# A change to a kernel

A Trainium2 kernel in Tile. Each change is traced through the code before it is run; then its result is given, and at the end why.

## The inputs

From the reference program:

~~~python
D_MODEL = 1024
BATCH = 1
SEQ = 1024
DEPTH = 1
N_HEADS = 8
HEAD_DIM = 64
ATTN_WIDTH = N_HEADS * HEAD_DIM
CONV_WIDTH = D_MODEL // 2
CONV_K = 3
FFN_CONV_K = 3
D_FF = 2816
Q_BLOCK = 128
N_MOD = 6
RMS_EPS = 1e-6
NEG_INF = -1e30
IN_SPLITS = [CONV_WIDTH, CONV_WIDTH, CONV_WIDTH,
             ATTN_WIDTH, ATTN_WIDTH, ATTN_WIDTH,
             N_HEADS,
             D_MODEL, D_MODEL]
IN_WIDTH = sum(IN_SPLITS)
IN_OFFSETS = list(np.cumsum(IN_SPLITS)[:-1])
kernel_name = "hybrid_shortconv_fox_convffn_adaln"
_drawn_inputs = setup_inputs
def setup_inputs(seed: int = 0) -> dict:
    key = jax.random.key(seed)
    ks = jax.random.split(key, 17)
    L = DEPTH
    def nrm(k, shape, s):
        return jax.random.normal(k, shape, jnp.float32) * s
    return {
        "x": nrm(ks[0], (BATCH, SEQ, D_MODEL), 1.0),
        "c": nrm(ks[1], (BATCH, D_MODEL), 1.0),
        "w_ada": nrm(ks[2], (L, D_MODEL, N_MOD * D_MODEL), 0.5 * D_MODEL ** -0.5),
        "b_ada": nrm(ks[3], (L, N_MOD * D_MODEL), 0.02),
        "norm1_g": 1.0 + nrm(ks[4], (L, D_MODEL), 0.02),
        "w_in": nrm(ks[5], (L, D_MODEL, IN_WIDTH), D_MODEL ** -0.5),
        "b_f": 3.0 + nrm(ks[6], (L, N_HEADS), 0.5),
        "conv_a_w": nrm(ks[7], (L, CONV_K, CONV_WIDTH), CONV_K ** -0.5),
        "q_norm_g": 1.0 + nrm(ks[8], (L, HEAD_DIM), 0.02),
        "k_norm_g": 1.0 + nrm(ks[9], (L, HEAD_DIM), 0.02),
        "w_branch_a": nrm(ks[10], (L, CONV_WIDTH, D_MODEL), CONV_WIDTH ** -0.5),
        "w_branch_b": nrm(ks[11], (L, ATTN_WIDTH, D_MODEL), ATTN_WIDTH ** -0.5),
        "w_out": nrm(ks[12], (L, D_MODEL, D_MODEL), D_MODEL ** -0.5),
        "norm2_g": 1.0 + nrm(ks[13], (L, D_MODEL), 0.02),
        "w_up": nrm(ks[14], (L, D_MODEL, 2 * D_FF), D_MODEL ** -0.5),
        "conv_ffn_w": nrm(ks[15], (L, FFN_CONV_K, 2 * D_FF), FFN_CONV_K ** -0.5),
        "w_down": nrm(ks[16], (L, D_FF, D_MODEL), D_FF ** -0.5),
    }
def setup_inputs(seed=0):
    import zlib
    import numpy as np
    out = dict(_drawn_inputs(seed))
    spreads = {}
    factors = {'norm1_g': 7.598,
     'b_f': 35.102,
     'q_norm_g': 64.0,
     'k_norm_g': 64.0,
     'norm2_g': 64.0,
     'w_branch_b': 3.641}
    for name, (base, spread) in spreads.items():
        noise = np.random.default_rng([zlib.crc32(name.encode()), seed]).standard_normal(out[name].shape)
        drawn = base * np.exp(spread * noise) if base else spread * noise
        out[name] = __import__('jax').numpy.asarray(drawn.astype(out[name].dtype))
    for name, factor in factors.items():
        out[name] = (out[name] * factor).astype(out[name].dtype)
    return out
~~~

## The kernel

This version passes the check below. Parts that the changes do not touch are left out, as marked.

~~~python
from contextlib import ExitStack
import concourse.bass as bass
import concourse.tile as tile
from concourse import mybir
from concourse.masks import make_identity
from concourse._compat import with_exitstack
F32 = mybir.dt.float32
F32R = mybir.dt.float32r
AF = mybir.ActivationFunctionType
ALU = mybir.AluOpType
AX = mybir.AxisListType
PSUM = bass.MemoryType.PSUM
DRAM = bass.MemoryType.DRAM
P = 128
S = 1024
D = 1024
NT = S // P
ND = D // P
NH = 8
HD = 64
CW = 512
DFF = 2816
NF = DFF // P
EPS = 1e-6
BIG = 1e30
O_CB, O_CC, O_CV, O_Q, O_K, O_V, O_GA, O_GB = 0, 512, 1024, 1536, 2048, 2560, 3080, 4104
@with_exitstack
def tile_hybrid_block(
# ... lines 29 to 43 left out
    norm2_g: bass.AP,
    w_up: bass.AP,
    conv_ffn_w: bass.AP,
    w_down: bass.AP,
    out: bass.AP,
):
    nc = tc.nc
    tensor, vector, scalar, gpsimd, sync = nc.tensor, nc.vector, nc.scalar, nc.gpsimd, nc.sync
    mm = tensor.matmul
    def f32(ap):
        return ap.bitcast(F32)
    cp = ctx.enter_context(tc.tile_pool(name="consts", bufs=1, side="left", reuse_waits="tile"))
    wp = ctx.enter_context(tc.tile_pool(name="weights", bufs=1, side="left", reuse_waits="tile"))
    dp = ctx.enter_context(tc.tile_pool(name="scratch", bufs=1, space=DRAM))
    def wfetch(src, n, m):
        ws = wp.tile([P, 1040], F32, tag="ws", name="ws", bufs=3)
        sync.dma_start(ws[:, : n * m].rearrange("p (n m) -> p n m", n=n), src)
        return ws, n, m
    def wsplit(fetched, eng=vector, pool=None):
        ws, n, m = fetched
        nb = 2 if pool is not None else 4
        wh = (pool or wp).tile([P, 1040], F32R, tag="wh", name="wh", bufs=nb)
        wl = (pool or wp).tile([P, 1040], F32R, tag="wl", name="wl", bufs=nb)
        scalar.activation(wh[:, : n * m], ws[:, : n * m], AF.Copy)
        eng.tensor_tensor(out=wl[:, : n * m], in0=ws[:, : n * m], in1=f32(wh[:, : n * m]), op=ALU.subtract)
        return tuple(t[:, : n * m].rearrange("p (n m) -> p n m", n=n) for t in (wh, wl))
    def wload(src, n, m):
        return wsplit(wfetch(src, n, m))
    def kview(w, c0, m):
        return w[:, c0 : c0 + m].rearrange("(k p) m -> p k m", p=P)
    def mac(acc, wh, wl, xh, xl, halves, start, stop):
        n = 512
        terms = ((wh, xh), (wh, xl), (wl, xh))
        for t, (w, xx) in enumerate(terms):
            for hf in halves:
                sl = slice(hf * n, hf * n + n)
                mm(acc[:, sl], w, xx[:, sl], start=start and t == 0, stop=stop and t == 2)
    ident = cp.tile([P, P], F32, name="ident")
    make_identity(nc, ident)
    ones = cp.tile([P, P], F32, name="ones")
    gpsimd.memset(ones, 1.0)
    upper = cp.tile([P, P], F32, name="upper")
    gpsimd.memset(upper, 1.0)
    gpsimd.affine_select(out=upper, in_=upper, pattern=[[1, P]], compare_op=ALU.is_ge, fill=0.0,
                         base=0, channel_multiplier=-1)
    tri = cp.tile([P, P], F32, name="tri")
    gpsimd.memset(tri, 0.0)
    gpsimd.affine_select(out=tri, in_=tri, pattern=[[-1, P]], compare_op=ALU.is_ge, fill=BIG,
                         base=0, channel_multiplier=1)
    epst = cp.tile([P, 1], F32, name="epst")
    gpsimd.memset(epst, EPS)
    mod = cp.tile([P, 48], F32, name="mod")
    a1 = cp.tile([P, ND], F32, name="a1")
    b1 = cp.tile([P, ND], F32, name="b1")
    a2 = cp.tile([P, ND], F32, name="a2")
    cT = cp.tile([P, ND], F32, name="cT")
    vT = cp.tile([P, 80], F32, name="vT")
    cwT = cp.tile([P, 3, 2 * NF], F32, name="cwT")
    qg = cp.tile([P, 1], F32, name="qg")
    kg = cp.tile([P, 1], F32, name="kg")
    bfb = cp.tile([P, NH], F32, name="bfb")
    ya_d = dp.tile([P, 2, 4, S], F32R, name="ya_d")
    q_d = dp.tile([2, 4, P, S], F32R, name="q_d")
    k_d = dp.tile([2, 4, P, S], F32R, name="k_d")
    v_d = dp.tile([S, NH, P], F32R, name="v_d")
    F_d = dp.tile([NH, NT, P], F32, name="F_d")
    g_d = dp.tile([2, ND, P, S], F32, name="g_d")
    yaw_d = dp.tile([ND, P, S], F32, name="yaw_d")
    psA = ExitStack()
    ps = psA.enter_context(tc.tile_pool(name="psA", bufs=1, space=PSUM, reuse_waits="tile"))
    hS = ExitStack()
    hp = hS.enter_context(tc.tile_pool(name="h", bufs=1, side="left", reuse_waits="tile"))
    hH = hp.tile([P, ND, S], F32R, name="hH")
    hL = hp.tile([P, ND, S], F32R, name="hL")
    def acc_tile(nm):
        return ps.tile([P, S], F32, tag="acc", name=nm, bufs=3)
    def aux_tile(nm):
        return ps.tile([P, 512], F32, tag="aux", name=nm, bufs=2)
    def newton_rsqrt(pool, v, n, nm, root_of=None):
        s = pool.tile([P, n], F32, tag="nr_s", name=nm + "s", bufs=2)
        y = pool.tile([P, n], F32, tag="nr_y", name=nm + "y", bufs=2)
        t = pool.tile([P, n], F32, tag="nr_t", name=nm + "t", bufs=2)
        r = pool.tile([P, n], F32, tag="nr_r", name=nm + "r", bufs=2)
        if root_of:
            scalar.activation(s, root_of[0], AF.Sqrt, scale=root_of[1], bias=epst)
        else:
            scalar.activation(s, v, AF.Sqrt)
        vector.reciprocal(y, s)
# ... lines 132 to 136 left out
    w0p = adaS.enter_context(tc.tile_pool(name="w0", bufs=1, side="right", reuse_waits="tile"))
    ap = adaS.enter_context(tc.tile_pool(name="ada", bufs=1, side="right", reuse_waits="tile"))
    headS = ExitStack()
    xp = headS.enter_context(tc.tile_pool(name="head", bufs=1, side="right", reuse_waits="tile"))
    def rows_in(srcs, nm):
        st = ap.tile([P, P], F32, tag="rows", name=nm, bufs=2)
        o = 0
        for s in srcs:
            scalar.dma_start(st[o : o + s.shape[0], :], s)
            o += s.shape[0]
        return st, o
    def rows_T(rows, nm):
        st, n = rows
        pt = aux_tile(nm + "p")
        tensor.transpose(pt[:, :n], st[:n, :], ident[:n, :n])
        return pt[:, :n]
    def rview(v):
        return v[0].rearrange("(n p) -> n p", p=P)
    def in_fetch(c0):
        return wfetch(kview(w_in[0], c0, P), 8, P)
    def in_tile(c0):
        return wsplit(in_fetch(c0))
    def ada_load(blocks, nm):
        wa = ap.tile([P, 2, 8, P], F32, tag="wa", name="wa" + nm, bufs=3)
        for i, b in enumerate(blocks):
            sync.dma_start(wa[:, i], kview(w_ada[0], b * P, P))
        return wa
    def ada_mul(wa, nm, ks=range(ND), acc=None):
        if acc is None:
            acc = ap.tile([P, 2, P], F32, tag="waacc", name="wc" + nm, bufs=2)
        for k in ks:
            if k == 0:
                vector.tensor_scalar(out=acc, in0=wa[:, :, 0, :], scalar1=cT[:, 0:1], scalar2=None, op0=ALU.mult)
                continue
            vector.scalar_tensor_tensor(out=acc, in0=wa[:, :, k, :], scalar=cT[:, k : k + 1], in1=acc,
                                        op0=ALU.mult, op1=ALU.add)
        return acc
    def ada_sum(acc, nm):
        pm = aux_tile("pm" + nm)
        for i in range(2):
            mm(pm[:, i : i + 1], acc[:, i, :], ones[:, 0:1], start=True, stop=True)
        return pm
# ... lines 179 to 184 left out
    def x_load(j, xt=None):
        if xt is None:
            xt = xp.tile([P, D], F32, tag="xt", name="xt", bufs=5)
        xts.append(xt)
        sync.dma_start(xt, x[0, j * P : (j + 1) * P, :])
    for j in range(5):
        x_load(j)
    x56 = ap.tile([P, 2, 8, P], F32, tag="wa", name="x56", bufs=3)
# ... lines 193 to 199 left out
    a1b = cp.tile([P, ND], F32, name="a1b")
    vector.scalar_tensor_tensor(out=a1b, in0=bada[:, 8:16], scalar=1.0, in1=n1g, op0=ALU.add, op1=ALU.mult)
    cols = lambda i: [o + i * P for o in (O_CC, O_CV, O_CB)]
    xhT = xp.tile([P, ND, S], F32, name="xhT")
    ms = xp.tile([P, NT], F32, name="ms")
    ms2 = xp.tile([P, NT], F32, name="ms2")
    junk = acc_tile("junk")
    was, wc, wf0, ws0 = {}, {}, [], []
    def x_square(j):
        scalar.activation(junk, xts[j], AF.Square, accum_out=ms[:, j : j + 1])
    def x_scale(j):
        js = slice(j, j + 1)
        vector.tensor_scalar(out=ms2[:, js], in0=ms[:, js], scalar1=1.0 / D, scalar2=EPS, op0=ALU.mult, op1=ALU.add)
        r = newton_rsqrt(xp, ms2[:, js], 1, "r1", root_of=(ms[:, js], 1.0 / D))
        gpsimd.tensor_scalar(out=xts[j], in0=xts[j], scalar1=r, scalar2=0.0, op0=ALU.mult, op1=ALU.add)
    def x_turn(j):
        for g in range(2):
            pt = aux_tile("xTp")
            for i in range(4):
                dd = 4 * g + i
                tensor.transpose(pt[:, i * P : (i + 1) * P], xts[j][:, dd * P : (dd + 1) * P], ident)
            dst = xhT[:, 4 * g : 4 * g + 4, j * P : (j + 1) * P]
            src = pt.rearrange("p (a b) -> p a b", a=4)
            if g == 0:
                vector.tensor_copy(dst, src)
            else:
                scalar.activation(dst, src, AF.Copy)
# ... lines 227 to 244 left out
    def h_mod(dd, pm):
        scalar.activation(b1[:, dd : dd + 1], pm[:, 0:1], AF.Identity, bias=bada[:, dd : dd + 1])
        scalar.activation(a1[:, dd : dd + 1], pm[:, 1:2], AF.Identity, scale=n1g[:, dd : dd + 1],
                          bias=a1b[:, dd : dd + 1])
    def h_tile(dd):
        a, b = a1[:, dd : dd + 1], b1[:, dd : dd + 1]
        hf = xp.tile([P, S], F32, tag="xt", name="hf", bufs=5)
        scalar.activation(hH[:, dd, :], xhT[:, dd, :], AF.Identity, scale=a, bias=b)
        gpsimd.tensor_scalar(out=hf, in0=xhT[:, dd, :], scalar1=a, scalar2=b, op0=ALU.mult, op1=ALU.add)
        gpsimd.tensor_tensor(out=hL[:, dd, :], in0=hf, in1=f32(hH[:, dd, :]),
                                                     op=ALU.subtract)
# ... lines 256 to 261 left out
        xh, xl = hH[:, dd, :], hL[:, dd, :]
# ... lines 263 to 276 left out
    def conv_tile(i, accs):
        cc, cv, cb = accs
        ccs = yp.tile([P, S], F32, tag="ccs", name="ccs", bufs=1)
        scalar.activation(ccs, cc, AF.Copy)
        p = yp.tile([P, S], F32, tag="p", name="p", bufs=1)
        vector.tensor_tensor(out=p, in0=cv, in1=ccs, op=ALU.mult)
        y = yp.tile([P, S], F32, tag="y", name="y", bufs=1)
        scalar.activation(y, p, AF.Copy, scale=caw[:, 2, i : i + 1])
# ... lines 285 to 287 left out
        ya = yp.tile([P, S], F32, tag="ya", name="ya", bufs=1)
        vector.tensor_tensor(out=ya, in0=cb, in1=y, op=ALU.mult)
        yh = yp.tile([P, S], F32R, tag="yh", name="yh", bufs=2)
        yl = yp.tile([P, S], F32R, tag="yl", name="yl", bufs=2)
# ... lines 292 to 296 left out
    yp = adaS.enter_context(tc.tile_pool(name="conv", bufs=1, side="right", reuse_waits="tile"))
    conv_tile(0, acc0)
    for nm, dst, src, f in (("rq", qg, q_norm_g, -0.125), ("rk", kg, k_norm_g, 1.0)):
        st = ap.tile([P, P], F32, tag="rows", name=nm, bufs=2)
        for r in range(2):
            sync.dma_start(st[0:1, r * HD : (r + 1) * HD], src)
        pt = aux_tile(nm + "p")
# ... lines 304 to 309 left out
    def mod_rest(b):
        pm = ada_sum(ada_mul(ada_load((b, b + 1), f"m{b}"), f"m{b}"), f"m{b}")
        vector.tensor_tensor(out=mod[:, b : b + 2], in0=pm[:, 0:2], in1=bada[:, b : b + 2], op=ALU.add)
    rest = list(range(16, 48, 2))
    for i in range(1, 4):
        accs = []
# ... lines 316 to 322 left out
        for _ in range(6):
            if rest:
                mod_rest(rest.pop(0))
    t8 = ap.tile([P, ND], F32, name="t8")
    vector.tensor_scalar(out=t8, in0=mod[:, 32:40], scalar1=1.0, scalar2=None, op0=ALU.add)
    vector.tensor_tensor(out=a2, in0=t8, in1=n2g, op=ALU.mult)
    g1, b2, g2 = mod[:, 16:24], mod[:, 24:32], mod[:, 40:48]
    adaS.close()
    bS = ExitStack()
    bp = bS.enter_context(tc.tile_pool(name="qkv", bufs=1, side="right", reuse_waits="tile"))
    def gate_tile(g, e, accs, pool, w=None):
        wh, wl = w or in_tile((O_GA, O_GB)[g] + e * P)
# ... lines 335 to 341 left out
        for hf in range(2):
            gs = pool.tile([P, 512], F32, tag="gs", name="gs", bufs=2)
# ... lines 344 to 350 left out
    def tok_pass(c0, width, evac, ngates=0):
# ... lines 352 to 356 left out
        late = []
        w1 = width // nsub
        for j in range(NT):
            if nsub == 1:
                acc = ps.tile([P, 512], F32, tag="acc", name="tokacc", bufs=3)
# ... lines 362 to 376 left out
        for _ in range(ngates):
# ... lines 378 to 381 left out
    def qk_evac(dst, gain):
        def f(j, outs):
            q = bp.tile([P, 512], F32, tag="q", name="q", bufs=2)
            scalar.activation(q, outs[0], AF.Copy)
            sq = bp.tile([P, 512], F32, tag="sq", name="sq", bufs=2)
            scalar.activation(sq, q, AF.Square)
            ss = bp.tile([P, NH], F32, tag="ss", name="ss", bufs=2)
            vector.tensor_reduce(out=ss, in_=sq.rearrange("p (h d) -> p h d", h=NH), op=ALU.add, axis=AX.X)
            v = bp.tile([P, NH], F32, tag="sv", name="sv", bufs=2)
            vector.tensor_scalar(out=v, in0=ss, scalar1=1.0 / HD, scalar2=EPS, op0=ALU.mult, op1=ALU.add)
            r = newton_rsqrt(bp, v, NH, "rq")
            qn = bp.tile([P, 512], F32, tag="qn", name="qn", bufs=3)
            vector.tensor_tensor(out=qn.rearrange("p (h d) -> p h d", h=NH), in0=q.rearrange("p (h d) -> p h d", h=NH),
                                 in1=r.unsqueeze(2).to_broadcast([P, NH, HD]), op=ALU.mult)
            def turn():
                pt = aux_tile("qT")
                for i in range(4):
                    tensor.transpose(pt[:, i * P : (i + 1) * P], qn[:, i * P : (i + 1) * P], ident)
                qh = bp.tile([P, 4, P], F32R, tag="qh", name="qh", bufs=2)
                ql = bp.tile([P, 4, P], F32R, tag="ql", name="ql", bufs=2)
                ptv = pt.rearrange("p (a b) -> p a b", a=4)
                scalar.activation(qh, ptv, AF.Copy, scale=gain)
                vector.scalar_tensor_tensor(out=ql, in0=ptv, scalar=gain, in1=f32(qh), op0=ALU.mult,
                                            op1=ALU.subtract)
                js = slice(j * P, (j + 1) * P)
                gpsimd.dma_start(f32(dst[0])[:, :, js].rearrange("a p t -> p a t"), f32(qh))
                gpsimd.dma_start(f32(dst[1])[:, :, js].rearrange("a p t -> p a t"), f32(ql))
            return turn
        return f
    zf = bp.tile([P, NT, NH], F32, name="zf")
    def v_evac(j, outs):
        vt = bp.tile([P, NH, 2, HD], F32R, tag="vt", name="vt", bufs=2)
        vs = bp.tile([P, 520], F32, tag="vs", name="vs", bufs=2)
        for i in range(2):
            scalar.activation(vs[:, 260 * i : 260 * i + 260], outs[i], AF.Copy)
        vv = vs[:, :512].rearrange("p (h d) -> p h d", h=NH)
        scalar.activation(vt[:, :, 0, :], vv, AF.Copy)
        vector.tensor_tensor(out=vt[:, :, 1, :], in0=vv, in1=f32(vt[:, :, 0, :]), op=ALU.subtract)
        vector.tensor_tensor(out=zf[:, j, :], in0=vs[:, 512:520], in1=bfb, op=ALU.add)
        gpsimd.dma_start(f32(v_d[j * P : (j + 1) * P]), f32(vt.rearrange("p h a d -> p h (a d)")))
        return lambda: None
    tok_pass(O_V, 520, v_evac)
    def small(nm):
        return bp.tile([P, NT * NH], F32, name=nm)
    z = zf.rearrange("p a b -> p (a b)")
    nz, u, w, lw, m, num, den, rd, lp, lf = (small(n) for n in "nz u w lw m num den rd lp lf".split())
    vector.tensor_scalar(out=nz, in0=z, scalar1=-1.0, scalar2=None, op0=ALU.mult)
    vector.tensor_tensor(out=nz, in0=nz, in1=z, op=ALU.min)
    scalar.activation(u, nz, AF.Exp)
    vector.tensor_scalar(out=w, in0=u, scalar1=1.0, scalar2=None, op0=ALU.add)
# ... lines 432 to 451 left out
    pF = aux_tile("pF")
    tensor.transpose(pF[:64, :P], Fs, ident)
    FT = bp.tile([64, P], F32, name="FT")
    vector.tensor_copy(FT, pF[:64, :P])
    for j in range(NT):
        gpsimd.dma_start(F_d[:, j, :], FT[8 * j : 8 * j + 8, :])
    tok_pass(O_K, 512, qk_evac(k_d, kg))
    tok_pass(O_Q, 512, qk_evac(q_d, qg), 2)
    bS.close()
    psA.close()
    ybS = ExitStack()
    ybp = ybS.enter_context(tc.tile_pool(name="yb", bufs=1, side="right", reuse_waits="tile"))
    yb = ybp.tile([P, 4, S], F32, name="yb")
    cS = ExitStack()
    yap = cS.enter_context(tc.tile_pool(name="ya0", bufs=1, side="right", reuse_waits="tile"))
    at = cS.enter_context(tc.tile_pool(name="attn", bufs=1, side="right", reuse_waits="tile"))
    pc = cS.enter_context(tc.tile_pool(name="psC", bufs=1, space=PSUM, reuse_waits="tile"))
    yaS = ExitStack()
    def gacc():
        return pc.tile([P, 512], F32, tag="gacc", name="gacc", bufs=3)
    def ya_load(pool, hf):
        t = pool.tile([P, 2, 4, 512], F32R, name=f"ya{hf}")
        sync.dma_start(f32(t), f32(ya_d)[:, :, :, hf * 512 : hf * 512 + 512])
        return t
    def fillers():
        def ya_units():
            for _ in range(2):
                for e in range(0, ND, 2):
                    yield lambda e=e: wfetch(kview(w_branch_a[0], e * P, 256), 4, 256)
        fetch = [lambda g=g, e=e: in_fetch((O_GA, O_GB)[g] + e * P) for g, e in gates] + list(ya_units())
        nxt = [wsplit(f()) for f in fetch[:1]]
        fetch = fetch[1:]
        def unit():
            u = nxt.pop(0)
            if fetch:
                nxt.append(wsplit(fetch.pop(0)()))
            return u
# ... lines 489 to 495 left out
        ya1 = ya_load(yaS.enter_context(tc.tile_pool(name="ya1", bufs=1, side="left", reuse_waits="tile")), 1)
        for hf, ya in enumerate((ya0, ya1)):
            for e in range(ND):
# ... lines 499 to 507 left out
                gs = at.tile([P, 512], F32, tag="gs", name="gs", bufs=2)
# ... lines 509 to 511 left out
    fill = fillers()
    def filler(n=1):
        for _ in range(n):
            next(fill, None)
    def attn_load(h):
        pr, r0 = h // 2, HD * (h % 2)
        qHL = at.tile([P, S], F32R, tag="qHL", name="qHL", bufs=2)
        kHH = at.tile([P, S], F32R, tag="kHH", name="kHH", bufs=2)
        kLL = at.tile([P, S], F32R, tag="kLL", name="kLL", bufs=1)
        vh = at.tile([P, NT, P], F32R, tag="vh", name="vh", bufs=2)
        G = at.tile([P, S], F32, tag="G", name="G", bufs=1)
# ... lines 523 to 532 left out
    def attn_scores(i, ld):
        qHL, kHH, kLL, vh, G = ld
        n = (i + 1) * P
        sp = pc.tile([P, S], F32, tag="sp", name="sp", bufs=1)
        for t, kk in enumerate((kHH, kLL)):
# ... lines 538 to 541 left out
        dmask = at.tile([P, P], F32, tag="dm", name="dm", bufs=2)
        gpsimd.tensor_tensor(out=dmask, in0=G[:, i * P : (i + 1) * P], in1=tri, op=ALU.add)
        L = at.tile([P, S], F32, tag="L", name="L", bufs=4)
        m0 = at.tile([P, 1], F32, tag="m0", name="m0", bufs=2)
        lo = i * P
# ... lines 547 to 549 left out
        if i:
            m1 = at.tile([P, 1], F32, tag="m1", name="m1", bufs=2)
            vector.tensor_tensor_reduce(out=L[:, :lo], in0=sp[:, :lo], in1=G[:, :lo], scale=1.0, scalar=3e38,
                                        op0=ALU.add, op1=ALU.min, accum_out=m1)
            mn = at.tile([P, 1], F32, tag="mn", name="mn", bufs=2)
            vector.tensor_tensor(out=mn, in0=m0, in1=m1, op=ALU.min)
        sm = at.tile([P, 1], F32, tag="sm", name="sm", bufs=2)
        scalar.activation(L[:, :n], L[:, :n], AF.Exp, scale=-1.0, bias=mn, accum_out=sm)
        rs = at.tile([P, 1], F32, tag="rs", name="rs", bufs=2)
# ... lines 559 to 561 left out
    def attn_turn(b, ip, Ps):
        pt = pc.tile([P, 2, 2, P], F32, tag="pt", name="pt", bufs=2)
        th = at.tile([P, 2, 2, P], F32R, tag="th", name="th", bufs=2)
        tl = at.tile([P, 2, 2, P], F32R, tag="tl", name="tl", bufs=2)
# ... lines 566 to 579 left out
        return th, tl
    def attn_pv(ot, b, ip, tt, vh):
        for t in range(2):
            for a in range(2):
                kt = 2 * b + 1 - a
                mm(ot, vh[:, kt, :], tt[t][:, a].rearrange("p e k -> p (e k)"),
                   start=b == ip and a == 0 and t == 0, stop=b == 0 and a == 1 and t == 1)
    NFILL = (3, 3, 3, 3)
# ... lines 588 to 596 left out
    for p, (h, ip) in enumerate(steps):
        nf = NFILL[ip]
# ... lines 599 to 607 left out
        ot = pc.tile([P, 256], F32, tag="ot", name="ot", bufs=1)
# ... lines 609 to 620 left out
        lowp = at.tile([HD, 256], F32, tag="lowp", name="lowp", bufs=1)
# ... lines 622 to 630 left out
    psD = ctx.enter_context(tc.tile_pool(name="psD", bufs=1, space=PSUM, reuse_waits="tile"))
    def acc4(nm):
        return psD.tile([P, S], F32, tag="acc", name=nm, bufs=4)
    mS = ExitStack()
    mp = mS.enter_context(tc.tile_pool(name="merged", bufs=1, side="left", reuse_waits="tile"))
    mH = mp.tile([P, ND, S], F32R, name="mH")
    mL = mp.tile([P, ND, S], F32R, name="mL")
    bp2 = ybS.enter_context(tc.tile_pool(name="branch", bufs=1, side="right", reuse_waits="tile"))
    ybH = bp2.tile([P, 4, S], F32R, name="ybH")
    ybL = bp2.tile([P, 4, S], F32R, name="ybL")
# ... lines 641 to 643 left out
    for e in range(ND):
# ... lines 645 to 647 left out
        for g in range(2):
            gt = bp2.tile([P, S], F32, tag="gt", name="gt", bufs=4)
            sync.dma_start(gt, g_d[g, e])
            scalar.activation(gt, gt, AF.Sigmoid)
            gts.append(gt)
        yw = bp2.tile([P, S], F32, tag="yw", name="yw", bufs=2)
        sync.dma_start(yw, yaw_d[e])
        gpsimd.tensor_tensor(out=gts[0], in0=yw, in1=gts[0], op=ALU.mult)
        acc = acc4("br")
        es = slice((e % 2) * P, (e % 2) * P + P)
        for k in range(4):
            mac(acc, wh[:, k, es], wl[:, k, es], ybH[:, k, :], ybL[:, k, :], (0, 1), k == 0, k == 3)
        vector.tensor_tensor(out=gts[1], in0=acc, in1=gts[1], op=ALU.mult)
        mf = gts[0]
        vector.tensor_tensor(out=mf, in0=gts[0], in1=gts[1], op=ALU.add)
        scalar.activation(mH[:, e], mf, AF.Copy)
        vector.tensor_tensor(out=mL[:, e], in0=mf, in1=f32(mH[:, e]), op=ALU.subtract)
    ybS.close()
    x1p = ctx.enter_context(tc.tile_pool(name="x1", bufs=1, side="right", reuse_waits="tile"))
    x1 = x1p.tile([P, ND, S], F32, name="x1")
    h2 = [None, None]
    h2[0] = [x1p.tile([P, ND, 512], F32R, name="h2" + a) for a in "HL"]
    eS = ExitStack()
    ep = eS.enter_context(tc.tile_pool(name="outproj", bufs=1, side="right", reuse_waits="tile"))
    sqs = [ep.tile([P, 512], F32, name="sqs0"), x1p.tile([P, 512], F32, name="sqs1")]
    hsl = [slice(0, 512), slice(512, 1024)]
    for e in range(ND):
        xb = ep.tile([P, S], F32, tag="xb", name="xb", bufs=2)
        for q in range(4):
            sync.dma_start(xb[32 * q : 32 * q + 32, :].rearrange("j (b i) -> j b i", i=32),
                           x[0, :, e * P + 32 * q : e * P + 32 * q + 32].rearrange("(b j) i -> j b i", j=32))
        vector.transpose(x1[:, e], xb)
    def mix_tile(e, w, halves):
        wh, wl = w
        acc = acc4("mix")
        for k in range(ND):
            mac(acc, wh[:, k, :], wl[:, k, :], mH[:, k, :], mL[:, k, :], halves, k == 0, k == ND - 1)
        sl = slice(512 * halves[0], 512 * halves[-1] + 512)
        vector.scalar_tensor_tensor(out=x1[:, e, sl], in0=acc[:, sl], scalar=g1[:, e : e + 1], in1=x1[:, e, sl],
                                    op0=ALU.mult, op1=ALU.add)
        for g in halves:
            if e == 0:
                scalar.activation(sqs[g], x1[:, e, hsl[g]], AF.Square)
            else:
                sq = ep.tile([P, 512], F32, tag="sq", name="sq", bufs=2)
                scalar.activation(sq, x1[:, e, hsl[g]], AF.Square)
                eng = vector if e == ND - 1 else gpsimd
                eng.tensor_tensor(out=sqs[g], in0=sqs[g], in1=sq, op=ALU.add)
    def norm2_sum(g):
        pst = acc4("st")
        for i in range(4):
            mm(pst[:, i : i + 1], sqs[g][:, i * P : (i + 1) * P], ones[:, 0:1], start=True, stop=True)
        v = x1p.tile([P, 4], F32, tag="v2", name="v2", bufs=2)
        vector.tensor_scalar(out=v, in0=pst[:, 0:4], scalar1=1.0 / D, scalar2=EPS, op0=ALU.mult, op1=ALU.add)
        return newton_rsqrt(x1p, v, 4, "r2")
    def norm2_spread(r):
        pb = acc4("pb")
        for i in range(4):
            dg = x1p.tile([P, P], F32, tag="diag", name="dg2", bufs=2)
            vector.tensor_scalar(out=dg, in0=ident, scalar1=r[:, i : i + 1], scalar2=None, op0=ALU.mult)
            mm(pb[:, i * P : (i + 1) * P], ones, dg, start=True, stop=True)
        rb = x1p.tile([P, 512], F32, tag="rb", name="rb", bufs=2)
        scalar.activation(rb, pb[:, :512], AF.Copy)
        return rb
    def make_h2(g, rb, tmp):
        for e in range(ND):
            xh = tmp("xh2")
            vector.tensor_tensor(out=xh, in0=x1[:, e, hsl[g]], in1=rb, op=ALU.mult)
            a, b = a2[:, e : e + 1], b2[:, e : e + 1]
            scalar.activation(h2[g][0][:, e], xh, AF.Identity, scale=a, bias=b)
            hf = tmp("hf2")
            gpsimd.tensor_scalar(out=hf, in0=xh, scalar1=a, scalar2=b, op0=ALU.mult, op1=ALU.add)
            vector.tensor_tensor(out=h2[g][1][:, e], in0=hf, in1=f32(h2[g][0][:, e]), op=ALU.subtract)
    wmix = {e: wload(kview(w_out[0], e * P, P), 8, P) for e in range(4)}
    for e in range(4):
        mix_tile(e, wmix[e], (0, 1))
    wmix = {e: wload(kview(w_out[0], e * P, P), 8, P) for e in range(4, ND)}
    for e in range(4, ND):
        mix_tile(e, wmix[e], (0,))
    mix_tile(4, wmix[4], (1,))
    r0 = norm2_sum(0)
    mix_tile(5, wmix[5], (1,))
    rb0 = norm2_spread(r0)
    make_h2(0, rb0, lambda nm: ep.tile([P, 512], F32, tag=nm, name=nm, bufs=2))
    mix_tile(6, wmix[6], (1,))
    mix_tile(7, wmix[7], (1,))
    eS.close()
    mS.close()
    fp = ctx.enter_context(tc.tile_pool(name="ffn", bufs=1, side="left", reuse_waits="tile"))
    h2[1] = [fp.tile([P, ND, 512], F32R, name="h2" + a + "1") for a in "HL"]
    def up_tile(n):
        return n, wload(kview(w_up[0], n * P, P), 8, P), acc4("up")
    def up_mm(u, halves):
        n, (wh, wl), acc = u
        for k in range(ND):
            for t, (w, a) in enumerate(((wh, 0), (wh, 1), (wl, 0))):
                for hf in halves:
                    mm(acc[:, hf * 512 : hf * 512 + 512], w[:, k, :], h2[hf][a][:, k, :],
                       start=k == 0 and t == 0, stop=k == ND - 1 and t == 2)
    def up_conv(up):
        n, _, acc = up
        u = fp.tile([P, S], F32, tag="u", name="u", bufs=3)
        scalar.activation(u, acc, AF.Copy, scale=cwT[:, 2, n : n + 1])
        for s in (1, 2):
            vector.scalar_tensor_tensor(out=u[:, s:], in0=acc[:, : S - s], scalar=cwT[:, 2 - s, n : n + 1],
                                        in1=u[:, s:], op0=ALU.mult, op1=ALU.add)
        return u
    def ff_finish(ups):
        gt, vl = (up_conv(u) for u in ups)
        scalar.activation(gt, gt, AF.Silu)
        vector.tensor_tensor(out=gt, in0=gt, in1=vl, op=ALU.mult)
        fh = fp.tile([P, S], F32R, tag="fh", name="fh", bufs=5)
        fl = fp.tile([P, S], F32R, tag="fl", name="fl", bufs=5)
        scalar.activation(fh, gt, AF.Copy)
        vector.tensor_tensor(out=fl, in0=gt, in1=f32(fh), op=ALU.subtract)
        return fh, fl
    def ff_tile(f):
        ups = [up_tile(f), up_tile(NF + f)]
        for u in ups:
            up_mm(u, (0, 1))
        return ff_finish(ups)
    def down(f0, ffs, last):
        nf = len(ffs)
        for e in range(ND):
            if e % 2 == 0:
                wh, wl = wload(w_down[0, f0 * P : (f0 + nf) * P, e * P : e * P + 256]
                               .rearrange("(k p) m -> p k m", p=P), nf, 256)
            es = slice((e % 2) * P, (e % 2) * P + P)
            acc = acc4("dn")
            for k, (fh, fl) in enumerate(ffs):
                mac(acc, wh[:, k, es], wl[:, k, es], fh, fl, (0, 1), k == 0, k == nf - 1)
            vector.scalar_tensor_tensor(out=x1[:, e], in0=acc, scalar=g2[:, e : e + 1], in1=x1[:, e],
                                        op0=ALU.mult, op1=ALU.add)
            if last:
                pt = acc4("ot")
                for j in range(NT):
                    tensor.transpose(pt[:, j * P : (j + 1) * P], x1[:, e, j * P : (j + 1) * P], ident)
                ot = fp.tile([P, S], F32, tag="u", name="ot", bufs=3)
                scalar.activation(ot, pt, AF.Copy)
                sync.dma_start(out[0, :, e * P : (e + 1) * P].rearrange("(j p) d -> p j d", p=P),
                               ot.rearrange("p (j d) -> p j d", j=NT))
    first = [up_tile(n) for n in (0, NF, 1, NF + 1)]
    up_mm(first[0], (0,))
    r1 = norm2_sum(1)
    up_mm(first[1], (0,))
    rb1 = norm2_spread(r1)
    make_h2(1, rb1, lambda nm: fp.tile([P, 512], F32, tag="u", name=nm, bufs=3))
    up_mm(first[2], (0,))
    up_mm(first[3], (0,))
    for u in first:
        up_mm(u, (1,))
    ready = [ff_finish(first[0:2]), ff_finish(first[2:4])]
    groups = [4, 4, 4, 4, 3, 3]
    f0, pend = 0, None
    for gi, gn in enumerate(groups):
        ffs = []
        for i in range(gn):
            ffs.append(ready.pop(0) if ready else ff_tile(f0 + i))
            if i == 0 and pend:
                down(*pend, False)
        pend = (f0, ffs)
        f0 += gn
    down(*pend, True)
_INS = ['x', 'c', 'w_ada', 'b_ada', 'norm1_g', 'w_in', 'b_f', 'conv_a_w', 'q_norm_g', 'k_norm_g',
        'w_branch_a', 'w_branch_b', 'w_out', 'norm2_g', 'w_up', 'conv_ffn_w', 'w_down']
_OUTS = [((1, 1024, 1024), 'float32')]
def kernel(**inputs):
# ... lines 815 to 818 left out
    from concourse.bass_utils import run_bass_kernel_spmd as _run
    nc = _bacc.Bacc("TRN2", target_bir_lowering=False, num_devices=1)
    arrays, args = {}, []
    for name in _INS:
        a = _np.ascontiguousarray(inputs[name])
        arrays[f"in_{name}_dram"] = a
        args.append(nc.dram_tensor(f"in_{name}_dram", a.shape, _mybir.dt.from_np(a.dtype), kind="ExternalInput").ap())
    for i, (shape, dtype) in enumerate(_OUTS):
        dt = _mybir.dt.from_np(_np.dtype(dtype))
        args.append(nc.dram_tensor(f"out_{i}_dram", shape, dt, kind="ExternalOutput").ap())
    with _tile.TileContext(nc) as tc:
# ... lines 830 to 833 left out
~~~

## The check

Each version is built for the chip and then run in the instruction-level simulator with its race detector on. The run must end, and the outputs must be finite and agree with the reference within bounds. A version can fail by a data race, a semaphore race, a deadlock, NaN or inf, wrong values, a read of memory that it has not written, or a refusal by the build. The simulator fills memory that was never written with NaN and refuses most reads of bytes that still belong to an earlier tile. Tile gives a tile its slot at its first write; tiles of one tag take their slots in the order in which the code first writes them, while other ready work may be reordered; a deadlock over slots is found when the kernel is built.

## Change 1, to the kernel above

~~~diff
--- before.py
+++ after.py
@@ -53,7 +53,8 @@
     def f32(ap):
         return ap.bitcast(F32)
     cp = ctx.enter_context(tc.tile_pool(name="consts", bufs=1, side="left", reuse_waits="tile"))
-    wp = ctx.enter_context(tc.tile_pool(name="weights", bufs=1, side="left", reuse_waits="tile"))
+    wS = ExitStack()
+    wp = wS.enter_context(tc.tile_pool(name="weights", bufs=1, side="left", reuse_waits="tile"))
     dp = ctx.enter_context(tc.tile_pool(name="scratch", bufs=1, space=DRAM))
     def wfetch(src, n, m):
         ws = wp.tile([P, 1040], F32, tag="ws", name="ws", bufs=3)
@@ -82,14 +83,6 @@
     make_identity(nc, ident)
     ones = cp.tile([P, P], F32, name="ones")
     gpsimd.memset(ones, 1.0)
-    upper = cp.tile([P, P], F32, name="upper")
-    gpsimd.memset(upper, 1.0)
-    gpsimd.affine_select(out=upper, in_=upper, pattern=[[1, P]], compare_op=ALU.is_ge, fill=0.0,
-                         base=0, channel_multiplier=-1)
-    tri = cp.tile([P, P], F32, name="tri")
-    gpsimd.memset(tri, 0.0)
-    gpsimd.affine_select(out=tri, in_=tri, pattern=[[-1, P]], compare_op=ALU.is_ge, fill=BIG,
-                         base=0, channel_multiplier=1)
     epst = cp.tile([P, 1], F32, name="epst")
     gpsimd.memset(epst, EPS)
     mod = cp.tile([P, 48], F32, name="mod")
@@ -109,6 +102,8 @@
     F_d = dp.tile([NH, NT, P], F32, name="F_d")
     g_d = dp.tile([2, ND, P, S], F32, name="g_d")
     yaw_d = dp.tile([ND, P, S], F32, name="yaw_d")
+    x1_d = dp.tile([ND, P, S], F32, name="x1_d")
+    ff_d = dp.tile([NF, P, S], F32, name="ff_d")
     psA = ExitStack()
     ps = psA.enter_context(tc.tile_pool(name="psA", bufs=1, space=PSUM, reuse_waits="tile"))
     hS = ExitStack()
@@ -408,6 +403,10 @@
                 gpsimd.dma_start(f32(dst[1])[:, :, js].rearrange("a p t -> p a t"), f32(ql))
             return turn
         return f
+    upper = bp.tile([P, P], F32, name="upper")
+    gpsimd.memset(upper, 1.0)
+    gpsimd.affine_select(out=upper, in_=upper, pattern=[[1, P]], compare_op=ALU.is_ge, fill=0.0,
+                         base=0, channel_multiplier=-1)
     zf = bp.tile([P, NT, NH], F32, name="zf")
     def v_evac(j, outs):
         vt = bp.tile([P, NH, 2, HD], F32R, tag="vt", name="vt", bufs=2)
@@ -466,6 +465,10 @@
     yap = cS.enter_context(tc.tile_pool(name="ya0", bufs=1, side="right", reuse_waits="tile"))
     at = cS.enter_context(tc.tile_pool(name="attn", bufs=1, side="right", reuse_waits="tile"))
     pc = cS.enter_context(tc.tile_pool(name="psC", bufs=1, space=PSUM, reuse_waits="tile"))
+    tri = at.tile([P, P], F32, name="tri")
+    gpsimd.memset(tri, 0.0)
+    gpsimd.affine_select(out=tri, in_=tri, pattern=[[-1, P]], compare_op=ALU.is_ge, fill=BIG,
+                         base=0, channel_multiplier=1)
     yaS = ExitStack()
     def gacc():
         return pc.tile([P, 512], F32, tag="gacc", name="gacc", bufs=3)
@@ -663,10 +666,15 @@
         scalar.activation(mH[:, e], mf, AF.Copy)
         vector.tensor_tensor(out=mL[:, e], in0=mf, in1=f32(mH[:, e]), op=ALU.subtract)
     ybS.close()
-    x1p = ctx.enter_context(tc.tile_pool(name="x1", bufs=1, side="right", reuse_waits="tile"))
+    NK = ND // 2
+    def operand(pool, nm):
+        return [pool.tile([P, NK, 512], F32R, name=nm + a) for a in "HL"]
+    upS = ExitStack()
+    h0p = upS.enter_context(tc.tile_pool(name="h20", bufs=1, side="right", reuse_waits="tile"))
+    B11, B21 = operand(h0p, "B11"), operand(h0p, "B21")
+    xS = ExitStack()
+    x1p = xS.enter_context(tc.tile_pool(name="x1", bufs=1, side="right", reuse_waits="tile"))
     x1 = x1p.tile([P, ND, S], F32, name="x1")
-    h2 = [None, None]
-    h2[0] = [x1p.tile([P, ND, 512], F32R, name="h2" + a) for a in "HL"]
     eS = ExitStack()
     ep = eS.enter_context(tc.tile_pool(name="outproj", bufs=1, side="right", reuse_waits="tile"))
     sqs = [ep.tile([P, 512], F32, name="sqs0"), x1p.tile([P, 512], F32, name="sqs1")]
@@ -685,6 +693,7 @@
         sl = slice(512 * halves[0], 512 * halves[-1] + 512)
         vector.scalar_tensor_tensor(out=x1[:, e, sl], in0=acc[:, sl], scalar=g1[:, e : e + 1], in1=x1[:, e, sl],
                                     op0=ALU.mult, op1=ALU.add)
+        sync.dma_start(x1_d[e, :, sl], x1[:, e, sl])
         for g in halves:
             if e == 0:
                 scalar.activation(sqs[g], x1[:, e, hsl[g]], AF.Square)
@@ -706,18 +715,18 @@
             dg = x1p.tile([P, P], F32, tag="diag", name="dg2", bufs=2)
             vector.tensor_scalar(out=dg, in0=ident, scalar1=r[:, i : i + 1], scalar2=None, op0=ALU.mult)
             mm(pb[:, i * P : (i + 1) * P], ones, dg, start=True, stop=True)
-        rb = x1p.tile([P, 512], F32, tag="rb", name="rb", bufs=2)
+        rb = x1p.tile([P, 512], F32, tag="rb", name="rb", bufs=1)
         scalar.activation(rb, pb[:, :512], AF.Copy)
         return rb
-    def make_h2(g, rb, tmp):
-        for e in range(ND):
-            xh = tmp("xh2")
-            vector.tensor_tensor(out=xh, in0=x1[:, e, hsl[g]], in1=rb, op=ALU.mult)
-            a, b = a2[:, e : e + 1], b2[:, e : e + 1]
-            scalar.activation(h2[g][0][:, e], xh, AF.Identity, scale=a, bias=b)
-            hf = tmp("hf2")
-            gpsimd.tensor_scalar(out=hf, in0=xh, scalar1=a, scalar2=b, op0=ALU.mult, op1=ALU.add)
-            vector.tensor_tensor(out=h2[g][1][:, e], in0=hf, in1=f32(h2[g][0][:, e]), op=ALU.subtract)
+    def make_h2(e, g, rb):
+        t = x1[:, e, hsl[g]]
+        vector.tensor_tensor(out=t, in0=t, in1=rb, op=ALU.mult)
+        gpsimd.tensor_scalar(out=t, in0=t, scalar1=a2[:, e : e + 1], scalar2=b2[:, e : e + 1], op0=ALU.mult,
+                             op1=ALU.add)
+        return t
+    def split(dst, kk, src, eng=vector):
+        scalar.activation(dst[0][:, kk], src, AF.Copy)
+        eng.tensor_tensor(out=dst[1][:, kk], in0=src, in1=f32(dst[0][:, kk]), op=ALU.subtract)
     wmix = {e: wload(kview(w_out[0], e * P, P), 8, P) for e in range(4)}
     for e in range(4):
         mix_tile(e, wmix[e], (0, 1))
@@ -728,86 +737,166 @@
     r0 = norm2_sum(0)
     mix_tile(5, wmix[5], (1,))
     rb0 = norm2_spread(r0)
-    make_h2(0, rb0, lambda nm: ep.tile([P, 512], F32, tag=nm, name=nm, bufs=2))
+    for e in range(ND):
+        split((B11, B21)[e // NK], e % NK, make_h2(e, 0, rb0))
     mix_tile(6, wmix[6], (1,))
     mix_tile(7, wmix[7], (1,))
     eS.close()
     mS.close()
-    fp = ctx.enter_context(tc.tile_pool(name="ffn", bufs=1, side="left", reuse_waits="tile"))
-    h2[1] = [fp.tile([P, ND, 512], F32R, name="h2" + a + "1") for a in "HL"]
-    def up_tile(n):
-        return n, wload(kview(w_up[0], n * P, P), 8, P), acc4("up")
-    def up_mm(u, halves):
-        n, (wh, wl), acc = u
-        for k in range(ND):
-            for t, (w, a) in enumerate(((wh, 0), (wh, 1), (wl, 0))):
-                for hf in halves:
-                    mm(acc[:, hf * 512 : hf * 512 + 512], w[:, k, :], h2[hf][a][:, k, :],
-                       start=k == 0 and t == 0, stop=k == ND - 1 and t == 2)
-    def up_conv(up):
-        n, _, acc = up
-        u = fp.tile([P, S], F32, tag="u", name="u", bufs=3)
+    fp = upS.enter_context(tc.tile_pool(name="ffn", bufs=1, side="left", reuse_waits="tile"))
+    T2, T3, T1, T4, B22 = (operand(fp, nm) for nm in "T2 T3 T1 T4 B22".split())
+    def prod(bank, w, k0, b, start, stop):
+        for kk in range(NK):
+            for t, (i, j) in enumerate(((0, 0), (0, 1), (1, 0))):
+                mm(bank, w[i][:, k0 + kk, :], b[j][:, kk, :], start=start and kk == 0 and t == 0,
+                   stop=stop and kk == NK - 1 and t == 2)
+    def up_fetch(n):
+        return wfetch(kview(w_up[0], n * P, P), 8, P)
+    def up_first(f):
+        raw = up_fetch(f)
+        x = wsplit(raw)
+        g = acc4("upg")
+        prod(g[:, :512], x, 0, B11, True, True)
+        s1 = fp.tile([P, 512], F32, tag="s1", name="s1", bufs=3)
+        scalar.activation(s1, g[:, :512], AF.Copy)
+        return f, raw[0], x, g, s1
+    def up_second(u):
+        f, raw, x, g, s1 = u
+        prod(g[:, :512], x, NK, B21, False, True)
+    def up_sums(f, gr=None):
+        if gr is None:
+            gr = up_fetch(f)[0]
+        vr = up_fetch(NF + f)[0]
+        H = NK * P
+        A11, A12, A21, A22 = gr[:, :H], gr[:, H : 2 * H], vr[:, :H], vr[:, H : 2 * H]
+        s23 = up.tile([P, 2 * H], F32, tag="s23", name="s23", bufs=1)
+        s14 = up.tile([P, 2 * H], F32, tag="s14", name="s14", bufs=1)
+        S2, S3, S1, S4 = s23[:, :H], s23[:, H:], s14[:, :H], s14[:, H:]
+        tt = gpsimd.tensor_tensor
+        tt(out=S3, in0=A11, in1=A21, op=ALU.subtract)
+        tt(out=S2, in0=A22, in1=S3, op=ALU.subtract)
+        tt(out=S1, in0=A21, in1=A22, op=ALU.add)
+        tt(out=S4, in0=A12, in1=S2, op=ALU.subtract)
+        return wsplit((s23, 8, P)), wsplit((s14, 8, P)), wsplit((A22, NK, P), gpsimd)
+    def up_rest(u, second=False):
+        f, raw, x, g, s1 = u
+        x23, x14, x22 = up_sums(f, raw if second else None)
+        v = acc4("upv")
+        tt = vector.tensor_tensor
+        lo, hi = slice(0, 512), slice(512, 1024)
+        prod(v[:, hi], x23, 0, T2, True, True)
+        U2 = up.tile([P, 512], F32, tag="U2", name="U2", bufs=1)
+        tt(out=U2, in0=v[:, hi], in1=s1, op=ALU.add)
+        if second:
+            up_second(u)
+        prod(v[:, lo], x23, NK, T3, True, True)
+        U3 = up.tile([P, 512], F32, tag="U3", name="U3", bufs=1)
+        tt(out=U3, in0=v[:, lo], in1=U2, op=ALU.add)
+        prod(g[:, hi], x14, 0, T1, True, True)
+        tt(out=v[:, hi], in0=g[:, hi], in1=U3, op=ALU.add)
+        prod(v[:, lo], x22, 0, T4, False, True)
+        tt(out=v[:, lo], in0=v[:, lo], in1=U2, op=ALU.add)
+        prod(g[:, hi], x14, NK, B22, False, True)
+        tt(out=g[:, hi], in0=g[:, hi], in1=U2, op=ALU.add)
+        gt, vl = up_conv(f, g), up_conv(NF + f, v)
+        scalar.activation(gt, gt, AF.Silu)
+        vector.tensor_tensor(out=gt, in0=gt, in1=vl, op=ALU.mult)
+        sync.dma_start(ff_d[f], gt)
+    def up_conv(n, acc):
+        u = up.tile([P, S], F32, tag="u", name="u", bufs=4)
         scalar.activation(u, acc, AF.Copy, scale=cwT[:, 2, n : n + 1])
         for s in (1, 2):
             vector.scalar_tensor_tensor(out=u[:, s:], in0=acc[:, : S - s], scalar=cwT[:, 2 - s, n : n + 1],
                                         in1=u[:, s:], op0=ALU.mult, op1=ALU.add)
         return u
-    def ff_finish(ups):
-        gt, vl = (up_conv(u) for u in ups)
-        scalar.activation(gt, gt, AF.Silu)
-        vector.tensor_tensor(out=gt, in0=gt, in1=vl, op=ALU.mult)
-        fh = fp.tile([P, S], F32R, tag="fh", name="fh", bufs=5)
-        fl = fp.tile([P, S], F32R, tag="fl", name="fl", bufs=5)
-        scalar.activation(fh, gt, AF.Copy)
-        vector.tensor_tensor(out=fl, in0=gt, in1=f32(fh), op=ALU.subtract)
-        return fh, fl
-    def ff_tile(f):
-        ups = [up_tile(f), up_tile(NF + f)]
-        for u in ups:
-            up_mm(u, (0, 1))
-        return ff_finish(ups)
-    def down(f0, ffs, last):
-        nf = len(ffs)
-        for e in range(ND):
-            if e % 2 == 0:
-                wh, wl = wload(w_down[0, f0 * P : (f0 + nf) * P, e * P : e * P + 256]
-                               .rearrange("(k p) m -> p k m", p=P), nf, 256)
-            es = slice((e % 2) * P, (e % 2) * P + P)
-            acc = acc4("dn")
-            for k, (fh, fl) in enumerate(ffs):
-                mac(acc, wh[:, k, es], wl[:, k, es], fh, fl, (0, 1), k == 0, k == nf - 1)
-            vector.scalar_tensor_tensor(out=x1[:, e], in0=acc, scalar=g2[:, e : e + 1], in1=x1[:, e],
+    u0, u1 = up_first(0), None
+    r1 = norm2_sum(1)
+    u1 = up_first(1)
+    rb1 = norm2_spread(r1)
+    up_second(u0)
+    up_second(u1)
+    for kk in range(NK):
+        b12, b22 = make_h2(kk, 1, rb1), make_h2(kk + NK, 1, rb1)
+        b11, b21 = x1[:, kk, hsl[0]], x1[:, kk + NK, hsl[0]]
+        t2 = fp.tile([P, 512], F32, tag="t2", name="t2", bufs=2)
+        vector.tensor_tensor(out=b11, in0=b12, in1=b11, op=ALU.subtract)
+        vector.tensor_tensor(out=t2, in0=b22, in1=b11, op=ALU.subtract)
+        split(T2, kk, t2)
+        gpsimd.tensor_tensor(out=b12, in0=b22, in1=b12, op=ALU.subtract)
+        gpsimd.tensor_tensor(out=b21, in0=b21, in1=t2, op=ALU.subtract)
+    for dst, o, g in ((T3, 0, 1), (T1, 0, 0), (T4, NK, 0), (B22, NK, 1)):
+        for kk in range(NK):
+            split(dst, kk, x1[:, o + kk, hsl[g]])
+    xS.close()
+    up = upS.enter_context(tc.tile_pool(name="up", bufs=1, side="right", reuse_waits="tile"))
+    up_rest(u0)
+    up_rest(u1)
+    for f in range(2, NF):
+        up_rest(up_first(f), True)
+    upS.close()
+    wS.close()
+    gp = ctx.enter_context(tc.tile_pool(name="ff", bufs=1, side="left", reuse_waits="tile"))
+    op = ctx.enter_context(tc.tile_pool(name="down", bufs=1, side="right", reuse_waits="tile"))
+    slots = [[gp.tile([P, S], F32R, name=f"ff{a}{i}") for a in "HL"] for i in range(NF)]
+    order = list(range(6, NF)) + list(range(6))
+    ffs = [slots[i] for i in order]
+    def down_fetch(src, n, m):
+        ws, wh, wl = (op.tile([P, 512], dt, tag=nm, name=nm, bufs=3)
+                      for nm, dt in (("dws", F32), ("dwh", F32R), ("dwl", F32R)))
+        w = n * m
+        sync.dma_start(ws[:, :w].rearrange("p (n m) -> p n m", n=n), src)
+        scalar.activation(wh[:, :w], ws[:, :w], AF.Copy)
+        vector.tensor_tensor(out=wl[:, :w], in0=ws[:, :w], in1=f32(wh[:, :w]), op=ALU.subtract)
+        return tuple(t[:, :w].rearrange("p (n m) -> p n m", n=n) for t in (wh, wl))
+    def ff_in(k):
+        h, l = ffs[k]
+        sync.dma_start(f32(l), ff_d[k])
+        scalar.activation(h, f32(l), AF.Copy)
+        vector.tensor_tensor(out=l, in0=f32(l), in1=f32(h), op=ALU.subtract)
+    def out_add(e, acc):
+        xt = op.tile([P, S], F32, tag="xt", name="xt", bufs=1)
+        sync.dma_start(xt, x1_d[e])
+        for hs in hsl if e == ND - 1 else (slice(0, S),):
+            vector.scalar_tensor_tensor(out=xt[:, hs], in0=acc[:, hs], scalar=g2[:, e : e + 1], in1=xt[:, hs],
                                         op0=ALU.mult, op1=ALU.add)
-            if last:
-                pt = acc4("ot")
-                for j in range(NT):
-                    tensor.transpose(pt[:, j * P : (j + 1) * P], x1[:, e, j * P : (j + 1) * P], ident)
-                ot = fp.tile([P, S], F32, tag="u", name="ot", bufs=3)
-                scalar.activation(ot, pt, AF.Copy)
-                sync.dma_start(out[0, :, e * P : (e + 1) * P].rearrange("(j p) d -> p j d", p=P),
-                               ot.rearrange("p (j d) -> p j d", j=NT))
-    first = [up_tile(n) for n in (0, NF, 1, NF + 1)]
-    up_mm(first[0], (0,))
-    r1 = norm2_sum(1)
-    up_mm(first[1], (0,))
-    rb1 = norm2_spread(r1)
-    make_h2(1, rb1, lambda nm: fp.tile([P, 512], F32, tag="u", name=nm, bufs=3))
-    up_mm(first[2], (0,))
-    up_mm(first[3], (0,))
-    for u in first:
-        up_mm(u, (1,))
-    ready = [ff_finish(first[0:2]), ff_finish(first[2:4])]
-    groups = [4, 4, 4, 4, 3, 3]
-    f0, pend = 0, None
-    for gi, gn in enumerate(groups):
-        ffs = []
-        for i in range(gn):
-            ffs.append(ready.pop(0) if ready else ff_tile(f0 + i))
-            if i == 0 and pend:
-                down(*pend, False)
-        pend = (f0, ffs)
-        f0 += gn
-    down(*pend, True)
+        return e, xt
+    def out_turn(e, xt):
+        pt = acc4("ot")
+        ot = op.tile([P, S], F32, tag="ot", name="ot", bufs=1)
+        n = NT // 2 if e == ND - 1 else NT
+        for j0 in range(0, NT, n):
+            sl = slice(j0 * P, (j0 + n) * P)
+            for j in range(j0, j0 + n):
+                tensor.transpose(pt[:, j * P : (j + 1) * P], xt[:, j * P : (j + 1) * P], ident)
+            scalar.activation(ot[:, sl], pt[:, sl], AF.Copy)
+            sync.dma_start(out[0, sl, e * P : (e + 1) * P].rearrange("(j p) d -> p j d", p=P),
+                           ot[:, sl].rearrange("p (j d) -> p j d", j=n))
+    accs = [acc4("dn") for _ in range(4)]
+    for k in range(NF):
+        ff_in(k)
+        wh, wl = down_fetch(w_down[0, k * P : (k + 1) * P, :512].rearrange("p (n m) -> p n m", n=4), 4, P)
+        for e in range(4):
+            mac(accs[e], wh[:, e, :], wl[:, e, :], ffs[k][0], ffs[k][1], (0, 1), k == 0, k == NF - 1)
+    late = [out_add(e, accs[e]) for e in range(1)]
+    done = list(range(1, 4))
+    for e in range(4, ND):
+        acc = acc4("dn")
+        for k0 in range(0, NF, 4):
+            n = min(4, NF - k0)
+            w = down_fetch(w_down[0, k0 * P : (k0 + n) * P, e * P : (e + 1) * P]
+                           .rearrange("(k p) m -> p k m", p=P), n, P)
+            lastk = k0 + n == NF
+            for hv in ((0,), (1,)) if lastk and e == ND - 1 else ((0, 1),):
+                for k in range(n):
+                    mac(acc, w[0][:, k, :], w[1][:, k, :], *ffs[k0 + k], hv, k0 + k == 0, k0 + k == NF - 1)
+            if late:
+                out_turn(*late.pop(0))
+                if done:
+                    d = done.pop(0)
+                    late.append(out_add(d, accs[d]))
+        late.append(out_add(e, acc))
+    while late:
+        out_turn(*late.pop(0))
 _INS = ['x', 'c', 'w_ada', 'b_ada', 'norm1_g', 'w_in', 'b_f', 'conv_a_w', 'q_norm_g', 'k_norm_g',
         'w_branch_a', 'w_branch_b', 'w_out', 'norm2_g', 'w_up', 'conv_ffn_w', 'w_down']
 _OUTS = [((1, 1024, 1024), 'float32')]
~~~

### Trace

1. The diff, in order:
 - `wp` moves into `wS`.
 - `upper` moves to pool `qkv`, `tri` to pool `attn`.
 - DRAM scratch `x1_d` and `ff_d` appear.
 - `x1p` goes into `xS`, above a new pool `h20` holding `B11`, `B21`.
 - `mix_tile` stores x1 to `x1_d`.
 - Tag `rb` drops to one buffer, and `make_h2` works in place in `x1`.
 - The up product becomes a seven-product scheme (`T1`..`T4`, `s23`, `s14`, `U2`, `U3`) in pools `ffn` and `up`, with results stored in `ff_d`.
 - The down product uses pools `ff` and `down`: tags `dws`, `dwh`, `dwl` (3 buffers each), `xt` (1), `ot` (1), and PSUM tag `acc` (4).

2. Moved constants. `upper` is set right after `qk_evac` is defined, before `tok_pass(O_V...)`; `tri` is set before `attn_scores`. The printed reader of `tri` is `in1=tri` there. No reader of `upper` is printed; the lines before `pF` are left out. Nothing printed reads either name earlier.

3. Algebra. Is every product paired correctly?
 - `up_sums` gives S3=A11-A21, S2=A22+A21-A11, S1=A21+A22, S4=A12-S2.
 - On the other side `b11` becomes B12-B11 (T1), `t2` becomes B22-T1 (T2), `b12` becomes B22-B12 (T3), and `b21` becomes B21-T2 (T4). The split loop reads those places: (0,1) T3, (0,0) T1, (NK,0) T4, (NK,1) B22.
 - U2=A11B11+S2T2 and U3=U2+S3T3. `v[:, hi]`=U3+S1T1, `v[:, lo]`=S3T3+A22T4+U2, and `g[:, hi]`=S1T1+S4B22+U2. Expanded, these are the value halves and the second gate half. `g[:, lo]`=A11B11+A12B21. All agree.

4. Written bits. `prod(v[:, lo], x22, 0, T4, False, True)` follows a group begun with start=True in the same bank. The Trainium skill's PSUM page says the bits stay set until another `first_mm` covers that bank, so on the chip it adds. `lo` and `hi` are separate 2 KiB banks of a 4 KiB tile, so the starts do not disturb each other. Each vector op has one PSUM input, the other being SBUF (`s1`, `U2`, `U3`); the GpSimd operands are all SBUF. Those operands are legal.

5. Residual. Does in-place `make_h2` spoil the later residual? `sync.dma_start(x1_d[e, :, sl], x1[:, e, sl])` is issued before those writes on a tracked tile, and `out_add` reads `x1_d`. For e=4..7 the halves are stored separately. Both are covered.

6. Up-phase slots. Tag `wh` (4): trip f=2 writes x, x23, x14, x22, and `up_second` reads x within the same trip, so the next trip's x finds its slot released. Tag `ws` (3): raw and vr are two per trip. Tag `acc`: g0, `st`, g1, `pb`, then v0 takes the slot of `st`, already read. For f=21, g and v follow pairs that have been consumed. `rb` with one buffer: rb0's last reader precedes rb1's write. This order holds together.

7. Space, bytes per partition. Printed constants come to about 2368.
 - Before `xS.close()`: weights 11·4160=45760; ffn 81920+6144+4096=92160; `h20` 32768; x1 pool about 38208. The sum is 211264 against about 208 KiB.
 - Down phase: `ff` 44·4096=180224; `down` 18432+4096+4096=26624; with constants 209216. This fits as well; both fit unless left-out constants exceed about 1,500 bytes, which no printed line shows.
 - Pools close in stack order: `up`, `ffn`, `h20`, then weights.

8. Down phase, first half. Four tiles `accs` dn0..dn3 are 2 banks each and fill all four `acc` slots (8 banks). For k=0..21 each accumulates: start at k=0, stop at k=21, with fetch buffers rotating by three. `late = [out_add(e, accs[e]) for e in range(1)]` then runs only e=0: it writes xt0 and reads dn0. dn0's slot is then free; dn1, dn2 and dn3 remain unread, since `done = list(range(1, 4))`.

9. Down phase, first trip at e=4, k0=0. `acc = acc4("dn")` is first written by `mac`, so dn4 takes dn0's slot. The `acc` slots are now dn4, dn1, dn2, dn3: none free. Next comes `out_turn(*late.pop(0))` for e=0. Its first transpose writes `pt = acc4("ot")`, which needs an `acc` slot. Which of the four can be released first?
 - dn4 is last read by `out_add(4, ...)` at the end of the e=4 loop, behind all its macs, and out_add(4) also needs an `xt` slot.
 - dn1 is last read by `out_add(1, accs[1])`, which follows this `out_turn` in the code. Other work may be reordered, so could it run first?
 - out_add(1) begins with `sync.dma_start(xt, x1_d[e])` into a new tile of tag `xt`, with `bufs=1`. The one slot holds xt0, whose last readers are the transposes of out_turn(0) into `pt`.
 - dn2 and dn3 come after xt1 in that same one-slot tag.

10. Can another order escape? Writing `pt` before dn4 would give `pt` the slot dn0 left. But tiles of one tag are first written in code order, and the code writes dn4 (the k0=0 `mac`) before `pt`. Letting xt1 exist beside xt0 would need a second `xt` buffer. So the cycle closes: pt waits for dn1 (or dn2, dn3, dn4); each of those waits for an `xt` slot; that slot waits for xt0's release; xt0's release waits for the transposes into pt. The wait has no timing element.

11. Remaining places. `ot` with one buffer only waits for its output DMA. The last-tile halves `((0,), (1,))` cover both halves of each k. `ff_in` writes `f32(l)` by DMA, makes `h` from it and then subtracts in place, all ordered by tile tracking. `attn_load`, `attn_turn`, `conv_tile`, `fillers`, `gate_tile`, `kernel`, `newton_rsqrt` and `tok_pass` are partly left out and touched only through the smaller constants pool.

12. Weighing. The arithmetic and the formed space totals hold. The circular wait between the four `acc` slots and the single `xt` slot is certain on every schedule, and slot cycles are detected while the kernel is built, before any simulated value exists. The forecast is a deadlock reported at the build, at the first transpose of `out_turn(0)`.

Verdict before the run: it deadlocks (chance of passing: 4 in 100).

### Result

The version deadlocked.

~~~text
DeadlockException: Deadlock detected!
Tile xt_11595 (needed by I-11596, InstDMACopy from kernel.py::858) is waiting for a slot of tag 'xt' (without tag= or offset=, a tile's tag is its name) of pool 'down' (bufs=1); all of that tag's slots are held by xt_11549.
Tile ot_11583 (needed by I-11585, InstMatmult from kernel.py::870) is waiting for a slot of tag 'acc' of pool 'psD' (bufs=4); all of that tag's slots are held by dn_10820, dn_10821, dn_10822, dn_11552.
Tile dwh_11885 (needed by I-11888, InstActivation from kernel.py::848) is waiting for a slot of tag 'dwh' (without tag= or offset=, a tile's tag is its name) of pool 'down' (bufs=3); all of that tag's slots are held by dwh_11783, dwh_11825, dwh_11855.
Tile dws_11966 (needed by I-11969, InstDMACopy from kernel.py::847) is waiting for a slot of tag 'dws' (without tag= or offset=, a tile's tag is its name) of pool 'down' (bufs=3); all of that tag's slots are held by dws_11884, dws_11914, dws_11944.
If the tiles on a line above must be live at the same time, raise bufs= for their tag or give some of them another tag.
  line 918, in kernel: with _tile.TileContext(nc) as tc:
~~~

## Why change 1 failed

Another version passed the same check. Against the failing version (the hunks that bear on the fault; 2 others are left out):

~~~diff
--- before.py
+++ after.py
@@ -859,9 +860,8 @@
         for hs in hsl if e == ND - 1 else (slice(0, S),):
             vector.scalar_tensor_tensor(out=xt[:, hs], in0=acc[:, hs], scalar=g2[:, e : e + 1], in1=xt[:, hs],
                                         op0=ALU.mult, op1=ALU.add)
-        return e, xt
-    def out_turn(e, xt):
-        pt = acc4("ot")
+        return e, xt, acc
+    def out_turn(e, xt, pt):
         ot = op.tile([P, S], F32, tag="ot", name="ot", bufs=1)
         n = NT // 2 if e == ND - 1 else NT
         for j0 in range(0, NT, n):
@@ -871,15 +871,16 @@
             scalar.activation(ot[:, sl], pt[:, sl], AF.Copy)
             sync.dma_start(out[0, sl, e * P : (e + 1) * P].rearrange("(j p) d -> p j d", p=P),
                            ot[:, sl].rearrange("p (j d) -> p j d", j=n))
-    accs = [acc4("dn") for _ in range(4)]
+    E0 = 3
+    accs = [acc4("dn") for _ in range(E0)]
     for k in range(NF):
         ff_in(k)
-        wh, wl = down_fetch(w_down[0, k * P : (k + 1) * P, :512].rearrange("p (n m) -> p n m", n=4), 4, P)
-        for e in range(4):
+        wh, wl = down_fetch(w_down[0, k * P : (k + 1) * P, : E0 * P].rearrange("p (n m) -> p n m", n=E0), E0, P)
+        for e in range(E0):
             mac(accs[e], wh[:, e, :], wl[:, e, :], ffs[k][0], ffs[k][1], (0, 1), k == 0, k == NF - 1)
     late = [out_add(e, accs[e]) for e in range(1)]
-    done = list(range(1, 4))
-    for e in range(4, ND):
+    done = list(range(1, E0))
+    for e in range(E0, ND):
         acc = acc4("dn")
         for k0 in range(0, NF, 4):
             n = min(4, NF - k0)
~~~

The message names a ring of two pairs. `ot_11583`, needed by a matmult (a transpose of `out_turn`), finds all four `acc` slots held by `dn_10820`, `dn_10821`, `dn_10822` and `dn_11552`: likely the accumulators for e=1, 2, 3 and 4. `xt_11595` finds the single `xt` slot held by `xt_11549`, likely the tile of e=0.

`accs = [acc4("dn") for _ in range(4)]` fills `acc`. `out_add(0)` reads one tile and frees it; the `mac` at e=4 takes that slot before `pt = acc4("ot")`. Now `pt` needs one of e=1 to 4 released. Each is released by its own `out_add`, which needs an `xt` tile; `bufs=1` holds e=0's until the transposes into `pt` read it. The rule comes from the section on the check: a slot is given at the first write, in code order within a tag, and a cycle is found at the build. The `dwh` and `dws` waits are likely consequences.

The repair has `out_add` return `acc` and `out_turn(e, xt, pt)` transpose into it, so no fifth `acc` tile is asked for, and `E0 = 3` leaves a slot for the next accumulator. This cures the ring. `xt` is not shown to change. Either half alone: not run.

On a chip. The build stops while the instructions are being ordered, so no program exists and nothing reaches a chip.

The trace in hindsight. The forecast was right. Steps 8 to 10 decided it, and the holders printed for `acc` and `xt` match them. A false step: step 11, which says attn_load, attn_turn and fillers are "touched only through the smaller constants pool"; all three allocate from `attn`, which gains `tri`, 128 × 4 = 512 bytes per partition. The space totals of step 7 recount to 211264 and 209216. The result settles the slot doubt; the arithmetic of steps 3 to 5 is not tested by it.

To carry over. When a change keeps several accumulators live across a later loop, list at each new tile's first write who holds every slot of its tag, and follow what each holder's last reader needs, including one-buffer tags in other pools.
